# A change to a kernel

A Trainium2 kernel in Tile for eight cores. Each change is traced through the code before it is run; then its result is given, and at the end why.

## The inputs

From the reference program:

~~~python
D_MODEL = 1024
BATCH = 1
SEQ = 512
DEPTH = 2
N_MIXERS = 2
N_CONV_LAYERS = (DEPTH + 1) // 2
N_SGU_LAYERS = DEPTH // 2
CONV_WIDTH = 3
SGU_WIDTH = 2 * D_MODEL
SGU_HEADS = 8
SGU_HEAD_DIM = SGU_WIDTH // SGU_HEADS
CHUNK = 128
N_EXPERTS = 16
N_GROUPS = 4
EXPERTS_PER_GROUP = N_EXPERTS // N_GROUPS
TOP_K = 2
EXPERT_FF = D_MODEL // 2
DEEPNORM_ALPHA = (2 * DEPTH) ** 0.25
DEEPNORM_BETA = (8 * DEPTH) ** -0.25
LN_EPS = 1e-5
kernel_name = 'hybrid_conv_sgu_grouped_moe_deepnorm'
_drawn_inputs = setup_float32
def setup_float32(seed: int = 0) -> dict:
    key = jax.random.key(0)
    ks = jax.random.split(key, 20)
    f32 = jnp.float32
    D, E, F = D_MODEL, N_EXPERTS, EXPERT_FF
    nrm = lambda k, shape, scale: jax.random.normal(k, shape, f32) * scale
    return {
        'x': nrm(ks[0], (BATCH, SEQ, D), 1.0),
        'a_w_in': nrm(ks[1], (N_CONV_LAYERS, D, 3 * D), D ** -0.5),
        'a_conv_w': nrm(ks[2], (N_CONV_LAYERS, CONV_WIDTH, D), CONV_WIDTH ** -0.5),
        'a_w_out': nrm(ks[3], (N_CONV_LAYERS, D, D), D ** -0.5 * DEEPNORM_BETA),
        'b_w_in': nrm(ks[4], (N_SGU_LAYERS, D, 2 * SGU_WIDTH), D ** -0.5),
        'b_ln_g': 1.0 + nrm(ks[5], (N_SGU_LAYERS, SGU_WIDTH), 0.02),
        'b_ln_b': nrm(ks[6], (N_SGU_LAYERS, SGU_WIDTH), 0.02),
        'b_ws': nrm(ks[7], (N_SGU_LAYERS, SGU_HEADS, CHUNK, CHUNK), CHUNK ** -0.5),
        'b_bs': 1.0 + nrm(ks[8], (N_SGU_LAYERS, SGU_HEADS, CHUNK), 0.1),
        'b_w_out': nrm(ks[9], (N_SGU_LAYERS, SGU_WIDTH, D), SGU_WIDTH ** -0.5 * DEEPNORM_BETA),
        'router_w': nrm(ks[10], (D, E), D ** -0.5),
        'router_bias': nrm(ks[11], (E,), 0.01),
        'moe_w_gate': nrm(ks[12], (DEPTH, E, D, F), D ** -0.5),
        'moe_w_up': nrm(ks[13], (DEPTH, E, D, F), D ** -0.5),
        'moe_w_down': nrm(ks[14], (DEPTH, E, F, D), F ** -0.5 * DEEPNORM_BETA),
        'ln_mix_g': 1.0 + nrm(ks[15], (DEPTH, D), 0.02),
        'ln_mix_b': nrm(ks[16], (DEPTH, D), 0.02),
        'ln_ffn_g': 1.0 + nrm(ks[17], (DEPTH, D), 0.02),
        'ln_ffn_b': nrm(ks[18], (DEPTH, D), 0.02),
    }
def setup_float32(seed=0):
    import zlib
    import numpy as np
    out = dict(_drawn_inputs(seed))
    spreads = {}
    factors = {'b_ln_g': 3.956, 'b_ln_b': 5.588}
    for name, (base, spread) in spreads.items():
        noise = np.random.default_rng([zlib.crc32(name.encode()), seed]).standard_normal(out[name].shape)
        drawn = base * np.exp(spread * noise) if base else spread * noise
        out[name] = __import__('jax').numpy.asarray(drawn.astype(out[name].dtype))
    for name, factor in factors.items():
        out[name] = (out[name] * factor).astype(out[name].dtype)
    return out
def setup_inputs():
    return {k: jnp.asarray(v).astype(jnp.bfloat16) for k, v in setup_float32(0).items()}
~~~

## The kernel

This version passes the check below. Parts that the changes do not touch are left out, as marked.

~~~python
import numpy as np
import ml_dtypes
import concourse.bass as bass
from contextlib import ExitStack, contextmanager
from concourse import mybir
F32 = mybir.dt.float32
I32 = mybir.dt.int32
BF = mybir.dt.bfloat16
ALU = mybir.AluOpType
ACT = mybir.ActivationFunctionType
AX = mybir.AxisListType
GROUPS = [list(range(8))]
ALPHA = 4.0 ** 0.25
EPS = 1e-5
C = 112
ROUNDS = (512 + C - 1) // C - 1
PIECES = ((0, 256), (256, 384), (384, 512))
def input_shard_spec():
    a = ("core_a", "core_b", "hbm")
    return {
        "a_conv_w": (None, None, a),
        "b_ln_g": (None, a),
        "b_ln_b": (None, a),
        "b_ws": (None, a, None, None),
        "b_bs": (None, a, None),
        "moe_w_gate": (None, a, None, None),
        "moe_w_up": (None, a, None, None),
        "moe_w_down": (None, a, None, None),
    }
def const_table():
    t = np.zeros((128, 4 * 128), np.float32)
    p = np.arange(128)
    t[p, p] = 1.0
    t[:, 128:256] = (p[:, None] < p[None, :])
    t[:, 256:384] = ((p[:, None] % 64) == (p[None, :] % 64)) / 1024.0
    t[:, 384:512] = p[None, :] + 1.0
    return t.astype(ml_dtypes.bfloat16)
def sel_table():
    t = np.zeros((16, 8, 128), np.float32)
    for v in range(8):
        for h in range(2):
            t[2 * v + h, v, h * 64:(h + 1) * 64] = 1.0
    return t.reshape(16, 1024).astype(ml_dtypes.bfloat16)
def kernel(tc, ins, outs):
    nc = tc.nc
    V, S, PE, G = nc.vector, nc.scalar, nc.tensor, nc.gpsimd
# ... lines 47 to 49 left out
    def after(inst, on, why="order"):
        tc.add_manual_dep(inst.ins, on.ins.name,
                          mybir.DependencyInfo(mybir.DependencyClass.Sync, mybir.DependencyReason.DATA), reason=why)
        return inst
    def follows(inst, on):
        tc.add_manual_dep(inst.ins, on.ins.name,
                          mybir.DependencyInfo(mybir.DependencyClass.NoSync, mybir.DependencyReason.DATA), reason="issue order")
    with ExitStack() as st:
        cp = st.enter_context(tc.sbuf_pool(name="consts", bufs=1))
        wk = st.enter_context(tc.sbuf_pool(name="work", bufs=1))
        sm = st.enter_context(tc.sbuf_pool(name="small", bufs=2))
        pp = st.enter_context(tc.psum_pool(name="ps", bufs=1))
        pw_ = st.enter_context(tc.psum_pool(name="warm", bufs=1))
        def bank(dt=F32, tag="bank"):
            n = 512 if dt == F32 else 1024
            return pp.tile([128, n], dt, tag=tag, name="bank", bufs=4 if tag == "bank" else 3)
        scr = pw_.tile([128, 512], F32, name="scr")
        filler = cp.tile([128, 512], BF, name="filler")
        V.memset(filler[:], 0.0)
        def warm(n, on=None):
            for i in range(n):
                m = PE.matmul(scr[:], lhsT=filler[:, 0:128], rhs=filler[:], start=True, stop=True)
                if on is not None:
                    after(m, on)
        def pulse(on, n=448):
            after(PE.matmul(scr[:, 0:n], lhsT=filler[:, 0:128], rhs=filler[:, 0:n], start=True, stop=True), on)
            return on
        dum = cp.tile([1, 1], F32, name="dum")
        def preload(func, src):
            S.activation(out=dum[:], in_=src, func=func)
        cst = cp.tile([128, 512], BF, name="cst")
        nc.scalar.dma_start(out=cst[:], in_=table[:])
        pid = nc.sync.partition_id()
        every = [cp.tile([128, 4, 512], BF, name=f"every{h}") for h in range(2)]
        ga = cp.tile([128, 4, 2], F32, name="ga")
        gA = cp.tile([128, 8, 64], BF, name="gA")
        x2T = [cp.tile([128, 2, 2, 512], BF, name=f"x2T{f}", tag=f"x2{f}") for f in range(2)]
        xr = [cp.tile([128, 2, 1024], BF, name=f"xr{j}", tag=f"rv{j}") for j in range(2)]
        w_in = cp.tile([128, 3, 8, 128], BF, name="w_in")
        wv = ins["a_w_in"][0].rearrange("(k p) (g c) -> g p k c", p=128, g=3)
        def load_x(j, eng):
            eng.dma_start(out=xr[j // 2][:, j % 2], in_=ins["x"][0, j * 128:(j + 1) * 128, :])
        def load_win(g, k0, k1):
            nc.sync.dma_start(out=w_in[:, g, k0:k1], in_=wv[g][:, k0:k1, bass.ds(pid * 128, 128)])
        load_x(0, nc.scalar)
        load_x(1, nc.scalar)
        preload(ACT.Sigmoid, filler[0:1, 0:1])
        load_win(1, 0, 8)
        load_x(2, nc.sync)
        load_x(3, nc.sync)
        load_win(2, 0, 8)
        load_win(0, 0, 4)
        load_win(0, 4, 8)
        rows = cp.tile([16, 512], BF, name="rows")
        rw = cp.tile([128, 8, 16], BF, name="rw")
        cw = cp.tile([128, 3], BF, name="cw")
        xo = cp.tile([128, 512], BF, name="xo")
        rb = cp.tile([64, 16], BF, name="rb")
        sel8 = cp.tile([16, 8, 128], BF, name="sel8")
        with nc.allow_non_contiguous_dma(reason="small vectors"):
            nc.gpsimd.dma_start(out=cw[:], in_=ins["a_conv_w"][0].rearrange("w c -> c w"))
            nc.gpsimd.dma_start(out=sel8[:].rearrange("p a b -> p (a b)"), in_=stable[:])
            for n, nm in enumerate(("ln_mix_g", "ln_mix_b", "ln_ffn_g", "ln_ffn_b")):
                nc.gpsimd.dma_start(out=rows[n * 4:(n + 1) * 4], in_=ins[nm].rearrange("l (h f) -> (l h) f", h=2))
            nc.sync.dma_start(out=rw[:], in_=ins["router_w"].rearrange("(k p) e -> p k e", p=128))
            nc.gpsimd.dma_start(out=rb[:], in_=ins["router_bias"].rearrange("(o e) -> o e", o=1).broadcast_to([64, 16]))
        wsr = cp.tile([128, 128], BF, name="wsr")
        grow = cp.tile([128, 256], BF, name="grow")
        bb = cp.tile([2, 256], BF, name="bb")
        sb2 = cp.tile([2, 4, 128], BF, name="sb2")
        V.memset(bb[:], 1.0)
        with nc.allow_non_contiguous_dma(reason="small vectors"):
            nc.scalar.dma_start(out=wsr[:], in_=ins["b_ws"][0, 0])
            nc.scalar.dma_start(out=sb2[1:2], in_=ins["b_bs"][0, 0:1, :].unsqueeze(1).broadcast_to([1, 4, 128]))
        for h in range(2):
            nc.sync.dma_start(out=xo[h * 64:(h + 1) * 64], in_=ins["x"][0][bass.ds(pid * 64, 64), h * 512:(h + 1) * 512])
        w_out = [cp.tile([128, 4, 1024], BF, name=f"w_out{q}", tag=f"so{q + 2}") for q in range(2)]
        wov = ins["a_w_out"][0].rearrange("(k p) d -> p k d", p=128)
        nc.sync.dma_start(out=w_out[0][:], in_=wov[:, 0:4])
        nc.sync.dma_start(out=w_out[1][:, 0:2], in_=wov[:, 4:6])
        nc.sync.dma_start(out=w_out[1][:, 2:4], in_=wov[:, 6:8])
        def load(t, src, on=None):
            d = nc.sync.dma_start(out=t, in_=src)
            return after(d, on) if on is not None else d
        wg, wu, wd = {}, {}, {}
        def load_gu(l, e, on):
            wg[l, e] = cp.tile([128, 8, 512], BF, name=f"wg{l}{e}", tag=f"wg{e}")
            wu[l, e] = cp.tile([128, 8, 512], BF, name=f"wu{l}{e}", tag=f"wu{e}")
            load(wg[l, e][:], ins["moe_w_gate"][l, e].rearrange("(k p) f -> p k f", p=128), on)
            load(wu[l, e][:], ins["moe_w_up"][l, e].rearrange("(k p) f -> p k f", p=128), on)
        def load_d(l, e, on):
            wd[l, e] = cp.tile([128, 4, 1024], BF, name=f"wd{l}{e}", tag=f"wd{e}")
            load(wd[l, e][:], ins["moe_w_down"][l, e].rearrange("(k p) f -> p k f", p=128), on)
        sg_in = cp.tile([128, 2, 8, 256], BF, name="sg_in")
# ... lines 144 to 146 left out
        def load_sgin(on):
            for g in (1, 0):
                load(sg_in[:, g], sv[g][:, :, bass.ds(pid * 256, 256)], on)
        def load_sgout(q, on):
            sg_out[q] = cp.tile([128, 4, 1024], BF, name=f"sg_out{q}", tag=f"so{q}")
            load(sg_out[q][:], sov[:, q * 4:(q + 1) * 4], on)
        with nc.allow_non_contiguous_dma(reason="small vectors"):
            nc.sync.dma_start(out=grow[:], in_=ins["b_ln_g"][0:1, :].broadcast_to([128, 256]))
            nc.sync.dma_start(out=bb[0:1], in_=ins["b_ln_b"][0:1, :])
        idb = cst[:, 0:128]
        ub = cst[:, 128:256]
        iota1 = cst[:, 384:384 + C]
        ones = cp.tile([128, 128], BF, name="ones")
        V.memset(ones[:], 1.0)
        warm(5)
        idf = cp.tile([128, 128], F32, name="idf")
        V.tensor_copy(idf[:], idb)
        pair = cp.tile([128, 128], F32, name="pair")
        V.tensor_copy(pair[:], cst[:, 256:384])
        cwf = cp.tile([128, 3], F32, name="cwf")
        V.tensor_copy(cwf[:], cw[:])
        dg = cp.tile([128, 3, 128], BF, name="dg")
# ... lines 169 to 171 left out
        ida = cp.tile([128, 2, 128], BF, name="ida")
        V.tensor_scalar(out=ida[:, 0], in0=idf[:], scalar1=a_hi, scalar2=None, op0=ALU.mult)
        V.tensor_scalar(out=ida[:, 1], in0=idf[:], scalar1=ALPHA - a_hi, scalar2=None, op0=ALU.mult)
        mhalf = cp.tile([128, 4], F32, name="mhalf")
        V.memset(mhalf[:], -0.5)
        onef = cp.tile([128, 128], F32, name="onef")
        V.memset(onef[:], 1.0)
        w4 = cp.tile([64, 4], F32, name="w4")
        for i in range(4):
            V.memset(w4[:, i:i + 1], float(4 - i))
        tie = cp.tile([64, 4, 4, 4], F32, name="tie")
# ... lines 183 to 185 left out
        thr = cp.tile([1, ROUNDS], F32, name="thr")
        for i in range(ROUNDS):
            V.memset(thr[:, i:i + 1], float((i + 1) * C))
        box = {}
        @contextmanager
        def exchanges(**named):
            with tc.collective(replica_groups=GROUPS, shared_outs=[t[:] for t in named.values()], sems=len(named)) as cc:
                box["cc"] = cc
                box["sem"] = dict(zip(named, cc.sems))
                yield
        def send(name, whole, kind, parts):
            n = 0
            for dst, src, pat, sizes in parts:
                n += box["cc"].remote_dma_broadcast_einops(dst, src, remote_sem=box["sem"][name], sizes=sizes or None, **{kind: pat})
            box["cc"].wait_inc(box["sem"][name], n, acquire=[whole])
        lnv = {}
        def ln_head(accs, logits=None):
            r = wk.tile([128, 512], F32, name="ln_r")
            junk = wk.tile([128, 512], BF, name="ln_junk")
            n = len(accs) + 1
            pst = bank()
            s12 = sm.tile([128, 2, n], F32, name=f"ln_s{n}")
            G.memset(s12[:, 0, n - 1:n], 0.0)
            G.memset(s12[:, 1, n - 1:n], EPS * 512)
            if logits is not None:
                pl, w = logits
                yT = wk.tile([128, 4, 128], F32, name="yT")
            for i, (lo, hi, p) in enumerate(accs):
                sl = slice(lo, hi)
                V.tensor_scalar(out=r[:, sl], in0=p, scalar1=1.0, scalar2=0.0, op0=ALU.mult, op1=ALU.add,
                                accum_out=s12[:, 0, i:i + 1])
                if i < n - 2:
                    S.activation(out=junk[:, sl], in_=r[:, sl], func=ACT.Square, accum_out=s12[:, 1, i:i + 1])
                else:
                    V.scalar_tensor_tensor(out=junk[:, sl], in0=r[:, sl], scalar=1.0, in1=r[:, sl], op0=ALU.mult,
                                           op1=ALU.mult, accum_out=s12[:, 1, i:i + 1])
                if logits is not None:
                    c0, c1 = lo // 128, hi // 128
                    pt = bank()
                    for c in range(c0, c1):
                        PE.transpose(pt[:, (c - c0) * 128:(c - c0 + 1) * 128], r[:, c * 128:(c + 1) * 128], idf[:])
                    S.copy(yT[:, c0:c1].rearrange("p a b -> p (a b)"), pt[:, 0:hi - lo])
            pi = PE.matmul(pst[:, 0:2 * n], lhsT=pair[:], rhs=s12[:].rearrange("p a b -> p (a b)"), start=True, stop=True)
            if logits is not None:
                for c in range(4):
                    for h in range(2):
                        box["pl"] = m = PE.matmul(pl[0:64, 0:16], lhsT=yT[:, c, h * 64:(h + 1) * 64], rhs=w[:, h, c],
                                                  start=(c == 0 and h == 0), stop=(c == 3 and h == 1))
                        if c == h == 0:
                            tc.add_manual_dep(m.ins, pi.ins.name, mybir.DependencyInfo(
                                mybir.DependencyClass.NoSync, mybir.DependencyReason.DATA), reason="statistics first")
            return r, (pst, n)
        def ln_mid(r, pst, g, keep=0):
            pst, n = pst
            mm = sm.tile([128, 2], F32, name="ln_mm")
            mi = V.tensor_reduce(out=mm[:], in_=pst[:, 0:2 * n].rearrange("p (a b) -> p a b", a=2), axis=AX.X, op=ALU.add)
            mu = mm[:, 0:1]
            box["mi"] = mi
            if keep:
                warm(keep, mi)
            nv = sm.tile([128, 1], F32, name="ln_nv")
            V.scalar_tensor_tensor(out=nv[:], in0=mu, scalar=mu, in1=mm[:, 1:2], op0=ALU.mult,
                                   op1=ALU.subtract, reverse1=True)
            rs = sm.tile([128, 1], F32, name="ln_rs")
            G.tensor_tensor(out=rs[:], in0=nv[:], in1=mhalf[:, 0:1], op=ALU.pow)
            t = wk.tile([128, 512], F32, name="ln_t")
            box["t"] = V.scalar_tensor_tensor(out=t[:], in0=r[:], scalar=mu, in1=g, op0=ALU.subtract, op1=ALU.mult)
            return mu, rs, t
        def ln_split(t, rs, b):
            y = wk.tile([128, 512], F32, name="ln_y")
            V.scalar_tensor_tensor(out=y[:], in0=t[:], scalar=rs[:], in1=b, op0=ALU.mult, op1=ALU.add)
            hi = wk.tile([128, 512], BF, name="y_hi")
            lo = wk.tile([128, 512], BF, name="y_lo")
            S.mul(hi[:], y[:], ALPHA)
            V.scalar_tensor_tensor(out=lo[:], in0=y[:], scalar=ALPHA, in1=hi[:], op0=ALU.mult, op1=ALU.subtract)
            return ((idb, hi), (idb, lo))
        def resid_into(p, lo, hi, res):
            for i, (m, y) in enumerate(res):
                PE.matmul(p, lhsT=m, rhs=y[:, lo:hi], start=(i == 0), stop=False)
        def overflow(l, nr, pos, acc):
            with tc.If(nr > 0):
                posr = sm.tile([128, 4, 2], F32, name="posr")
                V.tensor_scalar(out=posr[:], in0=pos[:], scalar1=float(-C), scalar2=None, op0=ALU.add)
                with tc.For_i(0, nr, 1):
                    P = wk.tile([128, 4, 2, C], BF, name="P2", tag="P")
                    Pg = wk.tile([128, 4, 2, C], BF, name="Pg2", tag="vn")
                    for j in range(4):
                        for e in range(2):
                            V.tensor_scalar(out=P[:, j, e], in0=iota1, scalar1=posr[:, j, e:e + 1], scalar2=None, op0=ALU.is_equal)
                            V.tensor_scalar(out=Pg[:, j, e], in0=iota1, scalar1=posr[:, j, e:e + 1],
                                            scalar2=ga[:, j, e:e + 1], op0=ALU.is_equal, op1=ALU.mult)
                    V.tensor_scalar(out=posr[:], in0=posr[:], scalar1=float(-C), scalar2=None, op0=ALU.add)
                    xg = wk.tile([128, 8, 2 * C], BF, name="xg2", tag="xg")
                    for k2 in range(4):
                        pg = bank()
                        for kk in range(2):
                            h, c = divmod(k2 * 2 + kk, 4)
                            for j in range(4):
                                PE.matmul(pg[:, kk * 2 * C:(kk + 1) * 2 * C], lhsT=every[h][:, j, c * 128:(c + 1) * 128],
                                          rhs=P[:, j].rearrange("p e c -> p (e c)"), start=(j == 0), stop=(j == 3))
                        V.tensor_copy(xg[:, 2 * k2:2 * k2 + 2].rearrange("p a b -> p (a b)"), pg[:, 0:4 * C])
# ... lines 287 to 290 left out
                    PT = wk.tile([C, 2, 4, 128], BF, name="PT2", tag="tT")
                    V.tensor_copy(PT[:].rearrange("p a b c -> p (a b c)"), pT[0:C, :])
                    ys = []
                    for e in range(2):
                        pa, pb = bank(), bank()
                        for w, p in ((wg[l, e], pa), (wu[l, e], pb)):
                            for k in range(8):
                                PE.matmul(p[0:C], lhsT=xg[:, k, e * C:(e + 1) * C], rhs=w[:, k], start=(k == 0), stop=(k == 7))
                        sg = wk.tile([C, 512], F32, name="sg2", tag="sg", bufs=2)
                        S.activation(out=sg[:], in_=pa[0:C], func=ACT.Silu)
                        hh = wk.tile([C, 512], BF, name="hh", tag="WTr")
                        V.tensor_tensor(out=hh[:], in0=pb[0:C], in1=sg[:], op=ALU.mult)
# ... lines 303 to 305 left out
                        hT = wk.tile([128, 4, C], BF, name="hT2", tag="hT", bufs=2)
                        V.tensor_copy(hT[:].rearrange("p a b -> p (a b)"), ph[:, 0:4 * C])
                        ye = wk.tile([C, 1024], BF, name=f"ye2{e}", tag=("ln_r", "yT")[e])
# ... lines 309 to 323 left out
        uf = cp.tile([128, 128], BF, name="uf")
        V.tensor_tensor(out=uf[:], in0=ub, in1=idb, op=ALU.add)
        WT = cp.tile([128, 128], BF, name="WT")
        def spatial():
            pw = bank(BF, "cmb")
            PE.transpose(pw[:, 0:128], wsr[:], idb)
            box["WT"] = V.tensor_tensor(out=WT[:], in0=pw[:, 0:128], in1=uf[:], op=ALU.mult)
            pS = bank(tag="cmb")
            PE.matmul(pS[0:1, 0:128], lhsT=ones[:, 0:1], rhs=WT[:], start=True, stop=True)
            S.copy(sb2[0:1], pS[0:1, 0:128].unsqueeze(1).broadcast_to([1, 4, 128]))
        def moe(accs, l):
            pl = bank()
            r, pst = ln_head(accs, (pl, gW[l]))
            mu, rs, t = ln_mid(r, pst, lnv[0, l][:])
            warm(5, box["pl"])
            z = sm.tile([64, 16], F32, name="z")
            V.scalar_tensor_tensor(out=z[:], in0=wsb[:, l, 0], scalar=mu[0:64, 0:1], in1=pl[0:64, 0:16], op0=ALU.mult,
                                   op1=ALU.subtract, reverse1=True)
            V.scalar_tensor_tensor(out=z[:], in0=z[:], scalar=rs[0:64], in1=wsb[:, l, 1], op0=ALU.mult, op1=ALU.add)
            yb = wk.tile([128, 512], BF, name="yb")
            tr = wk.tile([128, 512], F32, name="ln_tr")
            S.mul(tr[:, 256:512], t[:, 256:512], rs[:])
            G.tensor_tensor(out=yb[:, 256:512], in0=tr[:, 256:512], in1=lnv[1, l][:, 256:512], op=ALU.add)
            V.scalar_tensor_tensor(out=yb[:, 0:256], in0=t[:, 0:256], scalar=rs[:], in1=lnv[1, l][:, 0:256],
                                   op0=ALU.mult, op1=ALU.add)
            def share(h):
                send(f"every{h}", every[h][:], "repeat", [(every[h][:], yb[h * 64:(h + 1) * 64], "R (q j) f -> S (R q) j f", dict(q=16, j=4))])
            share(0)
            sc = sm.tile([64, 16], F32, name="sc")
# ... lines 353 to 356 left out
            bi = sm.tile([64, 4, 4], F32, name="bi")
            bi2 = bi[:].rearrange("p a b -> p (a b)")
            pulse(V.tensor_tensor(out=bi2, in0=sc[:], in1=rbf[:], op=ALU.add))
            prs = sm.tile([64, 4, 6], F32, name="prs")
# ... lines 361 to 363 left out
            dif = sm.tile([64, 4, 4, 4], F32, name="dif")
            V.tensor_tensor(out=dif[:], in0=bi[:].unsqueeze(2).broadcast_to([64, 4, 4, 4]),
                            in1=bi[:].unsqueeze(3).broadcast_to([64, 4, 4, 4]), op=ALU.subtract)
            gs = sm.tile([64, 4], F32, name="gs")
            pulse(V.tensor_reduce(out=gs[:], in_=prs[:], axis=AX.X, op=ALU.max))
            cmp = sm.tile([64, 4, 4, 4], F32, name="cmp")
            V.tensor_tensor(out=cmp[:], in0=dif[:], in1=tie[:], op=ALU.is_gt)
            gm = sm.tile([64, 1], F32, name="gm")
            pulse(V.tensor_reduce(out=gm[:], in_=gs[:], axis=AX.X, op=ALU.max))
            rank = sm.tile([64, 4, 4], F32, name="rank")
            V.tensor_reduce(out=rank[:], in_=cmp[:], axis=AX.X, op=ALU.add)
            cand = sm.tile([64, 4], F32, name="cand")
            pulse(V.scalar_tensor_tensor(out=cand[:], in0=gs[:], scalar=gm[:], in1=w4[:], op0=ALU.is_ge, op1=ALU.mult))
            wsel = sm.tile([64, 4, 4], F32, name="wsel")
            V.scalar_tensor_tensor(out=wsel[:], in0=rank[:], scalar=1.5, in1=sc[:].rearrange("p (a b) -> p a b", a=4),
                                   op0=ALU.is_lt, op1=ALU.mult)
            cm = sm.tile([64, 1], F32, name="cm")
            pulse(V.tensor_reduce(out=cm[:], in_=cand[:], axis=AX.X, op=ALU.max))
            gsum = sm.tile([64, 4], F32, name="gsum")
# ... lines 383 to 386 left out
            gat = sm.tile([64, 16], F32, name="gat")
# ... lines 388 to 393 left out
            mk = sm.tile([128, 4, 2], BF, name="mk")
# ... lines 395 to 401 left out
            pos = wk.tile([128, 4, 2], F32, name="pos")
# ... lines 403 to 407 left out
            P = wk.tile([128, 4, 2, C], BF, name="P")
# ... lines 409 to 411 left out
            cnt = sm.tile([1, 1], F32, name="cnt")
            V.tensor_reduce(out=cnt[:], in_=pcn[0:1, 0:2], axis=AX.X, op=ALU.max)
            nrt = sm.tile([1, ROUNDS], F32, name="nrt")
            nrf = sm.tile([1, 1], F32, name="nrf")
            V.tensor_scalar(out=nrt[:], in0=thr[:], scalar1=cnt[:], scalar2=0.0, op0=ALU.is_lt, op1=ALU.add, accum_out=nrf[:])
            nri = sm.tile([1, 1], I32, name="nri")
            V.tensor_copy(nri[:], nrf[:])
            acc = [wk.tile([128, 4, 2, 256], BF, name=f"acc{f}", tag=("vt", "uT")[f]) for f in range(2)]
            for f in range(2):
                G.memset(acc[f][:], 0.0)
            gab = sm.tile([128, 4, 2], BF, name="gab")
# ... lines 423 to 429 left out
            xg = wk.tile([128, 8, 2 * C], BF, name="xg")
            def chunk(p, k, j):
                h, c = divmod(k, 4)
                PE.matmul(p, lhsT=every[h][:, j, c * 128:(c + 1) * 128], rhs=P[:, j].rearrange("p e c -> p (e c)"),
                          start=(j == 0), stop=(j == 3))
# ... lines 435 to 440 left out
            for k2 in range(2, 4):
# ... lines 442 to 446 left out
                if k2 % 2 == 0:
                    V.tensor_copy(dst, pg[:, 0:4 * C])
                else:
                    S.copy(dst, pg[:, 0:4 * C])
            pT = bank(BF)
# ... lines 452 to 454 left out
            PT = wk.tile([C, 2, 4, 128], BF, name="PT")
# ... lines 456 to 459 left out
            gsl = sm.tile([C, 2], F32, name="gsl")
# ... lines 461 to 463 left out
            for e in range(2):
# ... lines 465 to 470 left out
                sg = wk.tile([128, 512], F32, name="sg", bufs=2)
                sgi = S.activation(out=sg[:, 0:4 * C], in_=pgt[:, 0:4 * C], func=ACT.Silu)
                hT = wk.tile([128, 4, C], BF, name="hT", bufs=2)
                box["hT"] = V.tensor_tensor(out=hT[:].rearrange("p a b -> p (a b)"), in0=pup[:, 0:4 * C], in1=sg[:, 0:4 * C], op=ALU.mult)
                hTs.append(hT)
                if e == 0:
                    y = wk.tile([128, 512], F32, name="ln_y")
                    hi = wk.tile([128, 512], BF, name="y_hi")
                    lo = wk.tile([128, 512], BF, name="y_lo")
                    after(S.mul(y[:], t[:], rs[:]), sgi)
                    G.tensor_tensor(out=y[:], in0=y[:], in1=lnv[1, l][:], op=ALU.add)
                    res = ((idb, hi), (idb, lo))
                else:
                    after(S.mul(hi[:], y[:], ALPHA), sgi)
            ys = []
            for e in range(2):
                ye = wk.tile([C, 1024], BF, name="ye", bufs=2)
                for f in range(2):
# ... lines 489 to 494 left out
                    if f == 0:
                        yei = V.tensor_scalar(out=ye[:, 0:512], in0=py[0:C], scalar1=gsl[:, e:e + 1], scalar2=None, op0=ALU.mult)
                        if e == 0:
                            after(V.scalar_tensor_tensor(out=lo[:], in0=y[:], scalar=ALPHA, in1=hi[:], op0=ALU.mult,
                                                         op1=ALU.subtract), yei)
                    else:
                        S.mul(ye[:, 512:1024], py[0:C], gsl[:, e:e + 1])
                ys.append(ye)
            nr = nc.values_load(nri[0:1, 0:1], min_val=0, max_val=ROUNDS)
            overflow(l, nr, pos, acc)
            part = cp.tile([128, 4096], BF, name="part", tag="pt")
            parts = {}
            n = 0
            for f, (lo, hi) in enumerate(PIECES):
                w = hi - lo
                parts[f] = part[:, lo * 8:hi * 8].rearrange("p (j h w) -> p j h w", j=4, h=2)
                jn = 256 // w
                for j0 in range(0, 4, jn):
# ... lines 513 to 515 left out
                    for j in range(j0, j0 + jn):
                        for h in range(2):
                            q = (j - j0) * 2 * w + h * w
                            if fold:
                                PE.matmul(pc[:, q:q + w], lhsT=idb, rhs=av[:, j - j0, h], start=True, stop=False)
                            for e in range(2):
                                o = (lo // 256) * 512 + h * 256 + lo % 256
# ... lines 523 to 528 left out
                    elif fold:
                        lasti = S.copy(dst.rearrange("p a b c -> p (a b c)"), pc[:])
                    else:
                        lasti = V.tensor_tensor(out=dst, in0=pc[:].rearrange("p (a b c) -> p a b c", a=jn, b=2), in1=av, op=ALU.add)
                    n += 1
                send(f"recv{f}", recv[f][:], "rearrange",
                     [(recv[f][h * 64:(h + 1) * 64], parts[f][:, :, h], "R (S q) j f -> S (q j) R f", dict(S=8, q=16))
                      for h in range(2)])
            if l == 1:
                warm(2, pci)
            else:
                box["pas"] = [bank(tag="cmb") for _ in range(2)]
                for c in range(2):
                    after(PE.matmul(box["pas"][c][:], lhsT=bb[:, c * 128:(c + 1) * 128], rhs=sb2[:].rearrange("p a b -> p (a b)"),
                                    start=True, stop=False), pci)
                preload(ACT.Gelu, part[0:1, 4 * 2 * 384 + 768:4 * 2 * 384 + 769])
            if l == 0:
                load_sgout(1, lasti)
            accs = []
            for f, (lo, hi) in enumerate(PIECES):
                p = bank()[:, 0:hi - lo]
                resid_into(p, lo, hi, res)
                for R in range(8):
                    m = PE.matmul(p, lhsT=idb, rhs=recv[f][:, R], start=False, stop=(R == 7))
                    if "rm" in box:
                        follows(m, box["rm"])
                    box["rm"] = m
                accs.append((lo, hi, p))
            for _ in range(2):
                follows(PE.matmul(scr[:], lhsT=filler[:, 0:128], rhs=filler[:], start=True, stop=True), m)
            return accs
        def out_proj(src, w, order, res):
            accs = []
            n = len(order)
            for lo, hi in ((0, 384), (384, 512)):
                po = bank(tag="cmb")[:, 0:hi - lo]
                resid_into(po, lo, hi, res)
                for i, k in enumerate(order):
                    for h in range(2):
                        lhsT, rhs = src(k), w(k)
                        m = PE.matmul(po[h * 64:(h + 1) * 64], lhsT=lhsT, rhs=rhs[:, h * 512 + lo:h * 512 + hi],
                                      start=False, stop=(i == n - 1))
                        box["po"] = m
                        if lo == 0 and i == 0 and h == 0:
                            first = m
                accs.append((lo, hi, po))
            return accs, first
        xT = cp.tile([128, 8, 512], BF, name="xT", tag="pt")
        pbch = {}
        def seq(m):
            if "pe" in box:
                follows(m, box["pe"])
            box["pe"] = m
        def flip(j):
            px = bank(BF)
            for k in range(8):
                seq(PE.transpose(px[:, k * 128:(k + 1) * 128], xr[j // 2][:, j % 2, k * 128:(k + 1) * 128], idb))
            box["flip"] = (S.copy if j == 2 else V.tensor_copy)(xT[:, :, j * 128:(j + 1) * 128], px[:].rearrange("p (k t) -> p k t", k=8))
        def proj(g, t0=0, t1=512, k0=0, k1=8):
            if g not in pbch:
                pbch[g] = bank(tag="cmb")
            for k in range(k0, k1):
                seq(PE.matmul(pbch[g][:, t0:t1], lhsT=w_in[:, g, k], rhs=xT[:, k, t0:t1], start=(k == 0), stop=(k == 7)))
        def idle(n):
            for _ in range(n):
                seq(PE.matmul(scr[:], lhsT=filler[:, 0:128], rhs=filler[:], start=True, stop=True))
        flip(0)
        flip(1)
# ... lines 597 to 603 left out
        csb = wk.tile([128, 512], F32, name="csb", tag="sg", bufs=2)
# ... lines 605 to 607 left out
        yc = wk.tile([128, 514], BF, name="yc")
        V.memset(yc[:, 0:2], 0.0)
        V.tensor_tensor(out=yc[:, 2:514], in0=pbch[2][:], in1=csb[:], op=ALU.mult)
# ... lines 611 to 614 left out
        zsb = wk.tile([128, 512], F32, name="zsb", tag="sg", bufs=2)
        S.copy(zsb[:], pz[:])
        gT = wk.tile([128, 512], BF, name="gT")
        gTi = V.tensor_tensor(out=gT[:], in0=pbch[0][:], in1=zsb[:], op=ALU.mult)
        rva, rvb = (cp.tile([128, 8, 256], BF, name=f"recv{f}", tag=f"rv{f}") for f in range(2))
        rvb = rvb[:].rearrange("p r f -> p (r f)")
        recv = [rva] + [rvb[:, q * 1024:(q + 1) * 1024].rearrange("p (r f) -> p r f", r=8) for q in range(2)]
        ex1 = st.enter_context(ExitStack())
        ex1.enter_context(exchanges(gA=gA, every0=every[0], every1=every[1], ga=ga, recv0=recv[0], recv1=recv[1], recv2=recv[2], x2T0=x2T[0], x2T1=x2T[1]))
        send("gA", gA[:], "rearrange", [(gA[:], gT[:], "R p (S t) -> S p R t", dict(S=8, t=64))])
        def ln_vec(l, ns, on=None):
            for n in ns:
                pb = bank(tag="cmb" if l else "bank")
                m = PE.matmul(pb[:], lhsT=sel8[:, n * 2 + l], rhs=rows[:], start=True, stop=True)
                if on is not None:
                    after(m, on)
                lnv[n, l] = cp.tile([128, 512], BF, name=f"lnv{n}{l}")
                S.copy(lnv[n, l][:], pb[:])
        ln_vec(0, range(4))
        plr = bank(BF)
        for c in range(4):
            seq(PE.transpose(plr[:, c * 16:(c + 1) * 16], rows[:, c * 128:(c + 1) * 128], idb[0:16, 0:16]))
        lnc = cp.tile([128, 4, 16], F32, name="lnc")
        follows(V.tensor_copy(lnc[:].rearrange("p a b -> p (a b)"), plr[:, 0:64]), gTi)
        rwf = cp.tile([128, 2, 4, 16], F32, name="rwf")
        V.tensor_copy(rwf[:].rearrange("p a b c -> p (a b c)"), rw[:].rearrange("p a b -> p (a b)"))
        rbf = cp.tile([64, 16], F32, name="rbf")
        follows(V.tensor_copy(rbf[:], rb[:]), box["flip"])
        gW = []
        red = cp.tile([128, 2, 2, 16], F32, name="red")
        for l in range(2):
            for n in range(2):
                w = cp.tile([128, 2, 4, 16], F32, name=f"gW{l}{n}") if n == 0 else wk.tile([128, 2, 4, 16], F32, name="bWt")
# ... lines 648 to 654 left out
        spatial()
        follows(box["WT"], gTi)
        warm(4, gTi)
        accs, _ = out_proj(lambda k: gA[:, k], lambda k: w_out[k // 4][:, k % 4], list(range(8)), ((ida[:, 0], xo), (ida[:, 1], xo)))
        prd = bank()
        follows(PE.matmul(prd[0:64, 0:64], lhsT=onef[:, 0:64], rhs=red[:].rearrange("p a b c -> p (a b c)"), start=True, stop=True), box["po"])
        wsb = cp.tile([64, 2, 2, 16], F32, name="wsb")
        V.tensor_copy(wsb[:].rearrange("p a b c -> p (a b c)"), prd[0:64, 0:64])
        accs = moe(accs, 0)
        r, pst = ln_head(accs)
        mu, rs, t = ln_mid(r, pst, lnv[2, 0][:], 5)
        yb = wk.tile([128, 512], BF, name="yb")
        yTo = [wk.tile([128, 2, 2, 64], BF, name=f"yTo{f}") for f in range(2)]
        for f in range(2):
            sl = slice(f * 256, (f + 1) * 256)
            ybi = V.scalar_tensor_tensor(out=yb[:, sl], in0=t[:, sl], scalar=rs[:], in1=lnv[3, 0][:, sl], op0=ALU.mult, op1=ALU.add)
            pt = bank(BF)
            for c in range(2):
                o = f * 256 + c * 128
                PE.transpose(pt[:, c * 128:(c + 1) * 128], yb[:, o:o + 128], idb)
            cpy = S.copy if f == 0 else V.tensor_copy
            cpy(yTo[f][:].rearrange("p c h t -> p (c h t)"), pt[:, 0:256])
            send(f"x2T{f}", x2T[f][:], "repeat", [(x2T[f][:], yTo[f][:], "R p c h t -> S p c h (R t)", dict(R=8, t=64))])
        warm(5, ybi)
        ex1.close()
        sall = cp.tile([128, 8, 8], F32, name="sall")
        tA = [cp.tile([128, 8, 64], BF, name=f"tA{c}") for c in range(2)]
        ex2 = st.enter_context(ExitStack())
        ex2.enter_context(exchanges(sall=sall, tA0=tA[0], tA1=tA[1], every0=every[0], every1=every[1], ga=ga, recv0=recv[0], recv1=recv[1], recv2=recv[2]))
        res1 = ln_split(t, rs, lnv[3, 0][:])
        vt = wk.tile([128, 4, 256], F32, name="vt")
        sts = sm.tile([128, 4, 2], F32, name="sts")
        pvs = [bank() for _ in range(4)]
        for T in range(4):
            for c in range(2):
                for h in range(2):
                    pvi = PE.matmul(pvs[T][:, 0:256], lhsT=x2T[0][:, c, h, T * 128:(T + 1) * 128], rhs=sg_in[:, 1, h * 4 + c],
                              start=(c == 0 and h == 0), stop=False)
                    if T == c == h == 0:
                        load_sgout(2, pvi)
        for T in range(4):
            for c in range(2):
                for h in range(2):
                    vlast = PE.matmul(pvs[T][:, 0:256], lhsT=x2T[1][:, c, h, T * 128:(T + 1) * 128], rhs=sg_in[:, 1, h * 4 + 2 + c],
                              start=False, stop=(c == 1 and h == 1))
            S.activation(out=vt[:, T], in_=pvs[T][:, 0:256], func=ACT.Gelu, accum_out=sts[:, T, 0:1])
            junk = wk.tile([128, 256], F32, name="vjunk", tag="ln_junk")
            stsi = V.scalar_tensor_tensor(out=junk[:], in0=vt[:, T], scalar=1.0, in1=vt[:, T], op0=ALU.mult, op1=ALU.mult,
                                          accum_out=sts[:, T, 1:2])
        send("sall", sall[:], "repeat", [(sall[:], sts[:].rearrange("p a b -> p (a b)"), "R p f -> S p R f", None)])
        uT = wk.tile([128, 2, 512], F32, name="uT")
        for c in range(2):
            pu = bank(tag="cmb" if c == 0 else "bank")
            for i in range(8):
                f, cc, h = i // 4, (i // 2) % 2, i % 2
                ui = PE.matmul(pu[:], lhsT=sg_in[:, 0, h * 4 + f * 2 + cc, c * 128:(c + 1) * 128], rhs=x2T[f][:, cc, h],
                          start=(i == 0), stop=(i == 7))
                follows(ui, vlast)
            gelu = S.activation(out=uT[:, c], in_=pu[:], func=ACT.Gelu)
        stt = sm.tile([128, 4, 2], F32, name="stt")
        stti = V.tensor_reduce(out=stt[:].rearrange("p a b -> p (a b)"), in_=sall[:].rearrange("p r f -> p f r"), axis=AX.X, op=ALU.add)
        load_sgout(3, stti)
        V.tensor_scalar(out=stt[:], in0=stt[:], scalar1=1.0 / 2048, scalar2=None, op0=ALU.mult)
        vv = sm.tile([128, 4, 1], F32, name="vv")
        V.tensor_tensor(out=vv[:], in0=stt[:, :, 0:1], in1=stt[:, :, 0:1], op=ALU.mult)
        vv_i = V.scalar_tensor_tensor(out=vv[:], in0=stt[:, :, 1:2], scalar=EPS, in1=vv[:], op0=ALU.add, op1=ALU.subtract)
        vr = sm.tile([128, 4, 1], F32, name="vr")
        G.tensor_tensor(out=vr[:].rearrange("p a b -> p (a b)"), in0=vv[:].rearrange("p a b -> p (a b)"), in1=mhalf[:], op=ALU.pow)
        vn = wk.tile([128, 4, 256], BF, name="vn")
        WTr = wk.tile([128, 4, 128], BF, name="WTr")
# ... lines 725 to 727 left out
        for T in range(4):
            if T < 2:
                follows(V.tensor_scalar(out=WTr[:, T], in0=WT[:], scalar1=vr[:, T], scalar2=None, op0=ALU.mult), vni)
            else:
                follows(gelu, S.mul(WTr[:, T], WT[:], vr[:, T]))
        tT = wk.tile([128, 2, 512], BF, name="tT")
        for c in range(2):
            pa = box["pas"][c]
            for T in range(4):
                PE.matmul(pa[:, T * 128:(T + 1) * 128], lhsT=vn[:, T, c * 128:(c + 1) * 128], rhs=WTr[:, T], start=False, stop=(T == 3))
            tTi = V.tensor_tensor(out=tT[:, c], in0=pa[:], in1=uT[:, c], op=ALU.mult)
            warm(2, tTi)
            send(f"tA{c}", tA[c][:], "rearrange", [(tA[c][:], tT[:, c], "R p (S t) -> S p R t", dict(S=8, t=64))])
        preload(ACT.Sigmoid, tT[0:1, 0, 0:1])
        accs, first = out_proj(lambda k: tA[k % 2][:, k // 2], lambda k: sg_out[k // 4][:, k % 4],
                               [R * 2 + c for c in range(2) for R in range(8)], res1)
        load_gu(1, 0, first)
        accs = moe(accs, 1)
        ex2.close()
        fin = [cp.tile([128, 8, 256], BF, name=f"fin{f}", tag=f"x2{f}") for f in range(2)]
        ex3 = st.enter_context(ExitStack())
        ex3.enter_context(exchanges(fin0=fin[0], fin1=fin[1]))
        r, pst = ln_head(accs)
        mu, rs, t = ln_mid(r, pst, lnv[2, 1][:])
        yb = wk.tile([128, 512], BF, name="yb")
        for f in range(2):
            sl = slice(f * 256, (f + 1) * 256)
            V.scalar_tensor_tensor(out=yb[:, sl], in0=t[:, sl], scalar=rs[:], in1=lnv[3, 1][:, sl], op0=ALU.mult, op1=ALU.add)
            send(f"fin{f}", fin[f][:], "repeat", [(fin[f][:], yb[:, sl], "R p f -> S p R f", None)])
        ex3.close()
        ov = out[0].rearrange("(r t) (h g f) -> g h t r f", r=8, h=2, g=2)
        for f in range(2):
            for h in range(2):
                eng = nc.sync if h == 0 else nc.scalar
                eng.dma_start(out=ov[f, h], in_=fin[f][h * 64:(h + 1) * 64])
~~~

## The check

Each version is built for the chip and then run in the instruction-level simulator with its race detector on. The run must end, and the outputs must be finite and agree with the reference within bounds. A version can fail by a data race, a semaphore race, a deadlock, NaN or inf, wrong values, a read of memory that it has not written, or a refusal by the build. The simulator fills memory that was never written with NaN and refuses most reads of bytes that still belong to an earlier tile. Tile gives a tile its slot at its first write; tiles of one tag take their slots in the order in which the code first writes them, while other ready work may be reordered; a deadlock over slots is found when the kernel is built. The race detector takes semaphore waits and drains, with what follows from them, as order. Queue order serves between TensorE's matmuls and transposes, except in the row-tile case below; on another engine it does not order a compute instruction's write after an earlier compute instruction's read, whatever the distance. It also counts as data races, when nothing orders them, two engines on one PSUM bank and 32-partition quadrant, reads included; two matmuls from different row tiles of one tiling mode into one bank and quadrant; and two Pool instructions in which different Q7 cores both read or both write the same 16 partitions, the cores being counted from each operand's start partition. A wait on an engine's compute instruction covers its earlier compute instructions. Most reads of SBUF or PSUM bytes last written under another tensor's name are refused, padding included.

## Change 1, to the kernel above

~~~diff
--- before.py
+++ after.py
@@ -3,6 +3,9 @@
 import concourse.bass as bass
 from contextlib import ExitStack, contextmanager
 from concourse import mybir
+from concourse.kernels.custom_comms.operand import get_peer_info
+from concourse.libnrt import PhysicalAddress
+from concourse.replica_groups import logical_to_physical_core_id
 F32 = mybir.dt.float32
 I32 = mybir.dt.int32
 BF = mybir.dt.bfloat16
@@ -27,6 +30,10 @@
         "moe_w_up": (None, a, None, None),
         "moe_w_down": (None, a, None, None),
     }
+def chip_first(arm):
+    rank = arm.logical % 8
+    phys = logical_to_physical_core_id(arm.logical - rank, arm.node_id_4)
+    return rank, PhysicalAddress.from_phys(phys, node_id=arm.node_id_4)
 def const_table():
     t = np.zeros((128, 4 * 128), np.float32)
     p = np.arange(128)
@@ -85,7 +92,7 @@
         gA = cp.tile([128, 8, 64], BF, name="gA")
         x2T = [cp.tile([128, 2, 2, 512], BF, name=f"x2T{f}", tag=f"x2{f}") for f in range(2)]
         xr = [cp.tile([128, 2, 1024], BF, name=f"xr{j}", tag=f"rv{j}") for j in range(2)]
-        w_in = cp.tile([128, 3, 8, 128], BF, name="w_in")
+        w_in = cp.tile([128, 3, 8, 128], BF, name="w_in", tag="w_in")
         wv = ins["a_w_in"][0].rearrange("(k p) (g c) -> g p k c", p=128, g=3)
         def load_x(j, eng):
             eng.dma_start(out=xr[j // 2][:, j % 2], in_=ins["x"][0, j * 128:(j + 1) * 128, :])
@@ -235,7 +242,7 @@
                             tc.add_manual_dep(m.ins, pi.ins.name, mybir.DependencyInfo(
                                 mybir.DependencyClass.NoSync, mybir.DependencyReason.DATA), reason="statistics first")
             return r, (pst, n)
-        def ln_mid(r, pst, g, keep=0):
+        def ln_mid(r, pst, g, keep=0, root=False):
             pst, n = pst
             mm = sm.tile([128, 2], F32, name="ln_mm")
             mi = V.tensor_reduce(out=mm[:], in_=pst[:, 0:2 * n].rearrange("p (a b) -> p a b", a=2), axis=AX.X, op=ALU.add)
@@ -247,7 +254,11 @@
             V.scalar_tensor_tensor(out=nv[:], in0=mu, scalar=mu, in1=mm[:, 1:2], op0=ALU.mult,
                                    op1=ALU.subtract, reverse1=True)
             rs = sm.tile([128, 1], F32, name="ln_rs")
-            G.tensor_tensor(out=rs[:], in0=nv[:], in1=mhalf[:, 0:1], op=ALU.pow)
+            if root:
+                V.reciprocal(out=rs[:], in_=nv[:])
+                S.activation(out=rs[:], in_=rs[:], func=ACT.Sqrt)
+            else:
+                G.tensor_tensor(out=rs[:], in0=nv[:], in1=mhalf[:, 0:1], op=ALU.pow)
             t = wk.tile([128, 512], F32, name="ln_t")
             box["t"] = V.scalar_tensor_tensor(out=t[:], in0=r[:], scalar=mu, in1=g, op0=ALU.subtract, op1=ALU.mult)
             return mu, rs, t
@@ -541,7 +552,7 @@
                 for c in range(2):
                     after(PE.matmul(box["pas"][c][:], lhsT=bb[:, c * 128:(c + 1) * 128], rhs=sb2[:].rearrange("p a b -> p (a b)"),
                                     start=True, stop=False), pci)
-                preload(ACT.Gelu, part[0:1, 4 * 2 * 384 + 768:4 * 2 * 384 + 769])
+            preload(ACT.Gelu if l == 0 else ACT.Sqrt, part[0:1, 4 * 2 * 384 + 768:4 * 2 * 384 + 769])
             if l == 0:
                 load_sgout(1, lasti)
             accs = []
@@ -678,9 +689,11 @@
         warm(5, ybi)
         ex1.close()
         sall = cp.tile([128, 8, 8], F32, name="sall")
+        fin = cp.tile([128, 2, 7, 256], BF, name="fin", tag="w_in")
+        fin = [fin[:, f] for f in range(2)]
         tA = [cp.tile([128, 8, 64], BF, name=f"tA{c}") for c in range(2)]
         ex2 = st.enter_context(ExitStack())
-        ex2.enter_context(exchanges(sall=sall, tA0=tA[0], tA1=tA[1], every0=every[0], every1=every[1], ga=ga, recv0=recv[0], recv1=recv[1], recv2=recv[2]))
+        ex2.enter_context(exchanges(sall=sall, tA0=tA[0], tA1=tA[1], every0=every[0], every1=every[1], ga=ga, recv0=recv[0], recv1=recv[1], recv2=recv[2], fin0=fin[0], fin1=fin[1]))
         res1 = ln_split(t, rs, lnv[3, 0][:])
         vt = wk.tile([128, 4, 256], F32, name="vt")
         sts = sm.tile([128, 4, 2], F32, name="sts")
@@ -743,20 +756,33 @@
                                [R * 2 + c for c in range(2) for R in range(8)], res1)
         load_gu(1, 0, first)
         accs = moe(accs, 1)
-        ex2.close()
-        fin = [cp.tile([128, 8, 256], BF, name=f"fin{f}", tag=f"x2{f}") for f in range(2)]
-        ex3 = st.enter_context(ExitStack())
-        ex3.enter_context(exchanges(fin0=fin[0], fin1=fin[1]))
         r, pst = ln_head(accs)
-        mu, rs, t = ln_mid(r, pst, lnv[2, 1][:])
+        mu, rs, t = ln_mid(r, pst, lnv[2, 1][:], root=True)
         yb = wk.tile([128, 512], BF, name="yb")
         for f in range(2):
             sl = slice(f * 256, (f + 1) * 256)
             V.scalar_tensor_tensor(out=yb[:, sl], in0=t[:, sl], scalar=rs[:], in1=lnv[3, 1][:, sl], op0=ALU.mult, op1=ALU.add)
-            send(f"fin{f}", fin[f][:], "repeat", [(fin[f][:], yb[:, sl], "R p f -> S p R f", None)])
-        ex3.close()
+        cc = box["cc"]
         ov = out[0].rearrange("(r t) (h g f) -> g h t r f", r=8, h=2, g=2)
-        for f in range(2):
-            for h in range(2):
-                eng = nc.sync if h == 0 else nc.scalar
-                eng.dma_start(out=ov[f, h], in_=fin[f][h * 64:(h + 1) * 64])
+        for arm in tc.SwitchCoreId([mybir.EngineType.Pool, mybir.EngineType.SP], n=128):
+            rank, first = chip_first(arm)
+            if rank:
+                to = get_peer_info(arm.pa, first)
+                for f in range(2):
+                    cc.remote_dma(fin[f][:, rank - 1], yb[:, f * 256:(f + 1) * 256], remote_sem=box["sem"][f"fin{f}"],
+                                  pid=to.peer_pid, routing_id=to.peer_routing_id, dma_engine_mask=to.peer_dma_mask)
+            else:
+                n = 0
+                for q in range(1, 8):
+                    pa = PhysicalAddress.from_phys(logical_to_physical_core_id(arm.logical + q, arm.node_id_4), node_id=arm.node_id_4)
+                    n += get_peer_info(pa, first).peer_dma_mask.bit_count()
+                for f in range(2):
+                    cc.wait_inc(box["sem"][f"fin{f}"], n, acquire=[fin[f][:]])
+                for f in range(2):
+                    for h in range(2):
+                        p = slice(h * 64, (h + 1) * 64)
+                        nc.sync.dma_start(out=ov[f, h][:, 0], in_=yb[p, f * 256:(f + 1) * 256])
+                for f in range(2):
+                    for h in range(2):
+                        nc.sync.dma_start(out=ov[f, h][:, 1:8], in_=fin[f][h * 64:(h + 1) * 64])
+        ex2.close()
~~~

### Trace

1. The diff, hunk by hunk.
   - Imports of `get_peer_info`, `PhysicalAddress`, `logical_to_physical_core_id`.
   - New helper `chip_first(arm)`: rank `arm.logical % 8` and the address of the chip's core 0.
   - `w_in` gets the explicit tag `"w_in"`.
   - `ln_mid` gains `root`. The root path uses `V.reciprocal` and an ACT Sqrt on `rs` in place of the Pool `pow`.
   - The preload now runs in both layers, with Sqrt for l == 1, reading `part[0:1, 3840:3841]`.
   - `fin` becomes one tile [128, 2, 7, 256] under tag `w_in`, cut into two APs, and both join ex2 as `fin0` and `fin1` (9 sems become 11).
   - The close of ex2 moves to the end and ex3 disappears.
   - The final all-to-all becomes a gather: ranks 1..7 send to rank 0, and rank 0 alone writes `out`.

2. Shape and space of `fin`. `w_in` is 3·8·128 = 3072 bf16 = 6144 B per partition. `fin` is 2·7·256 = 3584 bf16 = 7168 B. A shared tag takes the larger, so growth is 1024 B. The old `fin` tiles were 4096 B each in the `x2` tags, which x2T (2·2·512·2 = 4096 B) keeps at that size. Printed consts are roughly 152 KiB: four `so` tags 32, `wg`/`wu` 32, `wd` 16, `every` 8, x2 8, rv 8, sg_in 8, pt 8, lnv 8, w_in 7, the rest smaller. Work and small pools add roughly 48 KiB. That is about 200 against about 208 KiB, but some lines are left out, so no exact total can be formed. The growth is small.

3. Does any reader of `w_in` come after the slot passes to `fin`? `w_in` is read by `proj`, whose products feed `pbch` and then `gT`, all before ex1 opens. `fin` is first touched by the opening of ex2, after ex1 closes. The release of `w_in` hangs on those matmuls, long done. No later `w_in` write in the printed code asks for the slot back, so no slot cycle arises.

4. Can a peer's write reach rank 0's `fin` before rank 0 has given it up? Rank r sends `yb` after `moe(accs, 1)`. Inside that, it waits on `every0`, `recv0` and so on, whose counts need data from every core, rank 0 included, sent in rank 0's ex2. So rank 0 had entered ex2 with `fin` among its `shared_outs`. Its `w_in` matmuls also precede its own `gT` send, on which all of this depends. The order follows from data, whatever the entry handshake does.

5. Slots within `fin`. Rank 1 writes `fin[f][:, 0]`, rank 4 `fin[f][:, 3]`, rank 7 `fin[f][:, 6]`. Each is [128, 256], the shape of `yb[:, f*256:(f+1)*256]`. Seven senders fill all seven slots, disjointly. Rank 0 sends nothing. Hence every byte of `fin[f]` that rank 0 reads has a writer, under the name `fin`.

6. Semaphore counts. A sender passes `dma_engine_mask=to.peer_dma_mask` with `to = get_peer_info(arm.pa, first)`. Rank 0 sums `get_peer_info(pa, first).peer_dma_mask.bit_count()` for q = 1..7, where pa is built from `arm.logical + q`. For arm 0 these are logical 1..7; for arm 8 they are 9..15. Both sides evaluate the same function of (sender, first), provided `arm.pa` is the address of the arm's own core. If each engine in the mask posts one increment, n is exactly the arrivals for one f. The Trainium skill's "DMA: Bandwidth & Descriptors" has each participating engine's last descriptor as a strongly ordered +1, landing only after that engine's data; how a masked remote copy counts is not printed. Since `fin0` and `fin1` have separate semaphores, an f = 1 increment cannot meet the f = 0 wait. Each semaphore is waited once, for its full total.

7. Does any core wait for something no one sends? Ranks 1..7 have no `wait_inc` on `fin0` or `fin1`, and nobody increments those on them. Rank 0 receives seven sends per f. The ex2 close follows the arms on every core. Removing ex3 removes its entry and its two waits together with all their increments. No unmatched wait is left.

8. Output indexing. `ov[f, h]` is [64 t, 8 r, 256]. `ov[f, h][:, 0]` takes `yb[p, f*256:...]` with p = 0..63 or 64..127, shape [64, 256]. That is rank 0's own tokens, columns h·512 + f·256. `ov[f, h][:, 1:8]` takes `fin[f][h*64:(h+1)*64]`, [64, 7, 256]; slot 0 is rank 1 and goes to r = 1, slot 6 to r = 7. This matches the old `"R p f -> S p R f"` order when rank equals R and pid, and `xo` loads rows at `pid * 64`. DRAM regions are disjoint across the eight DMAs.

9. Are the reads by SP DMAs ordered behind the remote landing? `cc.wait_inc(..., acquire=[fin[f][:]])` names the whole of each half, and the DMAs read APs of the same tile, so Tile's tracking gives the edge. Both Pool and SP are listed in `SwitchCoreId`, so both have this arm. `yb` is written by VectorE before the switch and only read inside it; nothing writes it afterwards. A sender's `yb` is not reused either, so a late read of it meets no overwrite.

10. Does leaving ranks 1..7 without an `out` write matter? Before, every core wrote a full copy. Now only the chip's first core does. The lines that define `out` (47 to 49) are left out, and the check compares "the outputs" without saying on which core. If every core had its own compared copy, seven would be unwritten. This cannot be settled from the printed lines. The helper's explicit aim at the chip's first core fits one output taken there.

11. The root path. `nv` = E[r²] + eps − mu². The zero column and the `EPS * 512` column, summed over the two halves and divided by 1024, give eps once, so `nv` > 0. `V.reciprocal` is SBUF to SBUF, [128, 1] fp32, which is legal. Sqrt of 1/nv equals nv^−0.5. The skill's "ScalarE: Activation LUTs" recommends this very pair in place of Rsqrt, and measures sqrt off by at most 58 ULP, far below bf16 output rounding. The page warns of a function missing from the active set, but also states that the compiler inserts the needed loads, so the preload affects time only. The in-place use of `rs` is three tracked steps: V write, S read and write, V read.

12. The preload for l == 1 reads element 4·2·384 + 768 = 3840 of `part`, row 0. Piece 2 covers 384·8 = 3072 to 4096, so the element was written in this layer under the name `part`. Its output `dum` is written only by ScalarE.

13. Name reuse. `first` from `out_proj` is used in `load_gu(1, 0, first)` before the arm loop rebinds it. `n` inside `kernel` is likewise free. `cc = box["cc"]` is ex2's context, still open, and `box["sem"]` holds ex2's names including `fin0` and `fin1`. The ex2 close comes last. `t[:]` on a cut AP works as it does for `recv[1]`.

14. Weighing. No race, missing writer or miscount follows from the printed code. The riskiest new access is the remote write into `fin`, in bytes that were `w_in`. It is closed by the `every` and `recv` waits of layer 1 before a peer can send, and on the reading side by `acquire=[fin[f][:]]` with n from the same masks. Doubt remains over outputs on the other cores and over builder behaviour inside the switch. The forecast is a pass.

Verdict before the run: it passes the check (chance of passing: 77 in 100).

### Result

The version passed the check.

## Why change 1 passed

A near version read memory that it had not written, or went out of bounds:

~~~text
concourse.bass_interp.WorkerFailure: Worker process crashed during simulation: 2 (exit code 1), 3 (exit code 1), 4 (exit code 1), 5 (exit code 1), 6 (exit code 1), 8 (exit code 1)
Worker 2 raised RuntimeError: Attempt to read data for sbuf tensor fin_1205 (id: 145) accessed memory that's potentially conflicting with
- w_in_127 (line 95, id: 17)
(The other workers' errors are in this exception's `raised`, and on stderr.)
~~~

From that version to this one:

~~~diff
--- before.py
+++ after.py
@@ -764,5 +764,6 @@
             V.scalar_tensor_tensor(out=yb[:, sl], in0=t[:, sl], scalar=rs[:], in1=lnv[3, 1][:, sl], op0=ALU.mult, op1=ALU.add)
         cc = box["cc"]
-        for arm in tc.SwitchCoreId([mybir.EngineType.Pool], n=128):
+        ov = out[0].rearrange("(r t) (h g f) -> g h t r f", r=8, h=2, g=2)
+        for arm in tc.SwitchCoreId([mybir.EngineType.Pool, mybir.EngineType.SP], n=128):
             rank, first = chip_first(arm)
             if rank:
@@ -778,12 +779,10 @@
                 for f in range(2):
                     cc.wait_inc(box["sem"][f"fin{f}"], n, acquire=[fin[f][:]])
+                for f in range(2):
+                    for h in range(2):
+                        p = slice(h * 64, (h + 1) * 64)
+                        nc.sync.dma_start(out=ov[f, h][:, 0], in_=yb[p, f * 256:(f + 1) * 256])
+                for f in range(2):
+                    for h in range(2):
+                        nc.sync.dma_start(out=ov[f, h][:, 1:8], in_=fin[f][h * 64:(h + 1) * 64])
         ex2.close()
-        ov = out[0].rearrange("(r t) (h g f) -> g h t r f", r=8, h=2, g=2)
-        for f in range(2):
-            for h in range(2):
-                eng = nc.sync if h == 0 else nc.scalar
-                eng.dma_start(out=ov[f, h][:, 0:1], in_=yb[h * 64:(h + 1) * 64, f * 256:(f + 1) * 256].unsqueeze(1))
-        for f in range(2):
-            for h in range(2):
-                eng = nc.sync if h == 0 else nc.scalar
-                eng.dma_start(out=ov[f, h][:, 1:8], in_=fin[f][h * 64:(h + 1) * 64])
~~~

The place that could most easily break is the read of `fin` on ranks 1 to 7. Nobody sends to them, so there `fin` has only its slot, tag `"w_in"`, with the bytes of `w_in`.

In this version the output DMAs, `in_=fin[f][h * 64:(h + 1) * 64]` among them, stand in the `else` arm, and `mybir.EngineType.SP` is in the switch, so only rank 0 runs them. On rank 0, ranks 1 to 7 fill slots `rank - 1`, 0 to 6. `cc.wait_inc(..., n, acquire=[fin[f][:]])` makes this core's later reads of `fin[f]` wait for the counted arrivals.

The near version switched Pool alone and read `fin` after the switch, on every core. A dependent after the join waits for the largest count over the arms, and the join pads the other arms up to it. So on a sender the wait is met with no data there. The message names the pair, `fin_1205` against `w_in_127`. The deciding rule comes from the check and the message: most reads of SBUF or PSUM bytes last written under another tensor's name are refused, this DMA's read of `fin` among them. That the reading workers were senders is likely; the message gives worker numbers, not ranks.

On a chip. No chip run of this version is shown, and a pass in the simulator leaves that open.

The trace in hindsight. The forecast was right. The deciding steps are 5, which shows that all seven slots rank 0 reads have writers, and 9, which puts the reads behind the acquire in an arm that SP also has. Step 1 notes "rank 0 alone writes `out`", but no step asks what a sender would read from `fin`, which is what the near version got wrong. Step 7 leaves out that the join pads the counts of `fin0` and `fin1` on ranks 1 to 7. Step 10 rested on the left-out lines 47 to 49; the pass settles that this check accepts `out` from the first core alone. Step 3's first touch of `fin` at the opening of ex2 and step 6's count per masked engine were guesses about the builder. The pass shows no fault there.

To carry over. When an all-to-all becomes a gather to one core, check that every read of the receive buffer lies in the receiver's arm, with the reading engine listed in the switch, or that the other cores have written the buffer themselves under its own name, since a padded count after the join brings the other cores no data.
